# A change to a kernel

A Trainium2 kernel in Tile. Each change is traced through the code before it is run; then its result is given, and at the end why.

## The inputs

From the reference program:

~~~python
D_MODEL = 1024
BATCH = 1
SEQ = 256
DEPTH = 2
N_MIXERS = 2
HEAD_DIM = 64
N_HEADS = D_MODEL // HEAD_DIM
N_KV = 4
GQA = N_HEADS // N_KV
ROT_DIM = HEAD_DIM // 4
ROPE_THETA = 500000.0
NORM_EPS = 1e-6
Q_W = N_HEADS * HEAD_DIM
KV_W = N_KV * HEAD_DIM
CMP_LEN = 32
CMP_STRIDE = 16
CMP_HID = 4 * HEAD_DIM
SEL_BLOCK = 64
SEL_COUNT = 8
WINDOW = 256
NSA_Q_BLOCK = 32
NSA_IN = 2 * Q_W + 6 * KV_W + 3 * N_HEADS
MOBA_BLOCK = 256
MOBA_TOPK = 3
MOBA_Q_BLOCK = 8
MOBA_IN = 2 * Q_W + 2 * KV_W
N_A = (DEPTH + 1) // 2
N_B = DEPTH // 2
kernel_name = "nsa_moba_hybrid_adaln_trunk"
_drawn_inputs = setup_inputs
def setup_inputs(seed: int = 0) -> dict:
    key = jax.random.key(seed)
    ks = jax.random.split(key, 20)
    D = D_MODEL
    def nrm(k, shape, s):
        return jax.random.normal(k, shape, jnp.float32) * s
    x = nrm(ks[0], (BATCH, SEQ, D), 1.0)
    c = nrm(ks[1], (BATCH, D), 1.0)
    offset = jax.random.randint(ks[2], (BATCH, 1), 0, 4096, dtype=jnp.int32)
    positions = offset + jnp.arange(SEQ, dtype=jnp.int32)[None, :]
    return {
        "x": x,
        "c": c,
        "positions": positions,
        "norm_g": 1.0 + nrm(ks[3], (DEPTH, D), 0.02),
        "ada_w": nrm(ks[4], (DEPTH, D, 3 * D), 0.5 * D ** -0.5),
        "ada_b": nrm(ks[5], (DEPTH, 3 * D), 0.02),
        "nsa_w_in": nrm(ks[6], (N_A, D, NSA_IN), D ** -0.5),
        "nsa_w_out": nrm(ks[7], (N_A, Q_W, D), Q_W ** -0.5),
        "nsa_q_norm": 1.0 + nrm(ks[8], (N_A, HEAD_DIM), 0.02),
        "nsa_k_norm": 1.0 + nrm(ks[9], (N_A, 3, HEAD_DIM), 0.02),
        "nsa_cmp_pe": nrm(ks[10], (N_A, 2, CMP_LEN, HEAD_DIM), 0.1),
        "nsa_cmp_w1": nrm(ks[11], (N_A, 2, CMP_LEN * HEAD_DIM, CMP_HID), (CMP_LEN * HEAD_DIM) ** -0.5),
        "nsa_cmp_b1": nrm(ks[12], (N_A, 2, CMP_HID), 0.02),
        "nsa_cmp_w2": nrm(ks[13], (N_A, 2, CMP_HID, HEAD_DIM), CMP_HID ** -0.5),
        "nsa_gate_b": nrm(ks[14], (N_A, 3 * N_HEADS), 0.1),
        "moba_w_in": nrm(ks[15], (N_B, D, MOBA_IN), D ** -0.5),
        "moba_w_out": nrm(ks[16], (N_B, Q_W, D), Q_W ** -0.5),
        "moba_q_norm": 1.0 + nrm(ks[17], (N_B, HEAD_DIM), 0.02),
        "moba_k_norm": 1.0 + nrm(ks[18], (N_B, HEAD_DIM), 0.02),
    }
def setup_inputs(seed=0):
    import zlib
    import numpy as np
    out = dict(_drawn_inputs(seed))
    spreads = {}
    factors = {'norm_g': 8.0,
     'ada_b': 5.996,
     'nsa_q_norm': 8.0,
     'nsa_k_norm': 8.0,
     'nsa_cmp_pe': 8.0,
     'nsa_cmp_b1': 8.0,
     'nsa_gate_b': 8.0,
     'moba_q_norm': 8.0,
     'moba_k_norm': 8.0}
    for name, (base, spread) in spreads.items():
        noise = np.random.default_rng([zlib.crc32(name.encode()), seed]).standard_normal(out[name].shape)
        drawn = base * np.exp(spread * noise) if base else spread * noise
        out[name] = __import__('jax').numpy.asarray(drawn.astype(out[name].dtype))
    for name, factor in factors.items():
        out[name] = (out[name] * factor).astype(out[name].dtype)
    return out
~~~

## The kernel

This version passes the check below. Parts that the changes do not touch are left out, as marked.

~~~python
from contextlib import ExitStack, contextmanager, nullcontext
import concourse.bass as bass
import concourse.tile as tile
from concourse import mybir
from concourse._compat import with_exitstack
from concourse.masks import make_identity
from concourse.tensor_handle import PSumTensorHandle, SBTensorHandle
F32 = mybir.dt.float32
F32R = mybir.dt.float32r
BF16 = mybir.dt.bfloat16
I32 = mybir.dt.int32
AF = mybir.ActivationFunctionType
OP = mybir.AluOpType
AX = mybir.AxisListType
P = 128
S = 256
D = 1024
HEADS = 16
KVH = 4
HD = 64
EPS = 1e-6
MASKED = -2e38
INV_FREQ = [float(500000.0 ** (-j / 8.0)) for j in range(8)]
TWO_PI = (6.28125, 0.0019350051879882812, 3.019916050062982e-07)
ROUND = 12582912.0
SIN = [1.0, -1 / 6, 1 / 120, -1 / 5040, 1 / 362880, -1 / 39916800, 1 / 6227020800]
COS = [1.0, -1 / 2, 1 / 24, -1 / 720, 1 / 40320, -1 / 3628800, 1 / 479001600, -1 / 87178291200]
ROW_C, ROW_G, ROW_ADA, ROW_B1, ROW_PE, ROWS = 0, 8, 24, 72, 76, 108
TICK = 10240 / 3
DEEP = 2e4
TILED, LATER, PAUSE, SWITCH = -0.5, 0, 93.0, 440.0
SHORT_ROWS, SMALL, BEHIND, EARLY_RATE = 1.1, 7e4, 5500.0, 348.0
ISSUE, FIRST_BYTE, RATE, LANDED = 450.0, 1500.0, 315.0, 700.0
LATER_BY = [
    (109, 110, -64), (255, 255, 155), (307, 310, -51), (316, 317, -56), (330, 330, 298), (350, 350, 26),
    (404, 404, -523), (418, 418, -148), (458, 458, 188), (564, 564, 165), (575, 575, 105), (581, 582, 328),
    (590, 591, 340), (592, 593, 157), (642, 642, 137), (656, 657, -300), (670, 670, -135), (769, 769, -427),
    (773, 773, -171), (796, 796, -102), (826, 826, -43), (853, 856, -25), (880, 880, 210), (883, 884, -96),
    (886, 886, -96), (999, 999, -31), (1001, 1003, -92), (1004, 1005, -26), (1020, 1020, -107), (1027, 1027, 99),
    (1030, 1031, 164), (1042, 1042, -53), (1046, 1046, 311), (1085, 1085, -83), (1090, 1090, 40), (1112, 1116, -127),
    (1118, 1120, -96), (1122, 1125, -108), (1129, 1129, -284), (1268, 1268, -48), (1270, 1270, -191),
    (1294, 1294, -82), (1295, 1298, -309), (1301, 1302, -136), (1418, 1423, -294), (1823, 1826, -396),
    (1835, 1835, 117), (1848, 1848, 80), (1850, 1850, 121), (1865, 1865, 132), (1870, 1870, 104), (1917, 1917, 72),
    (1963, 1964, 313), (1970, 1970, -194), (1972, 1972, -191), (1989, 1989, 241), (2002, 2002, 64), (2014, 2014, 133),
    (2016, 2016, 149), (2083, 2083, 241), (2274, 2274, -138), (2279, 2279, -44), (2295, 2295, 224), (2479, 2479, 324),
]
SHIFT = {i: d for a, b, d in LATER_BY for i in range(a, b + 1)}
HOLD = {
    120: 16500, 167: 22100, 305: 52600, 312: 37600, 383: 32300, 385: 34800, 390: 48600, 395: 51100, 499: 79600,
    503: 79600, 951: 114700, 1239: 173400, 1371: 179400, 1543: 193600, 1558: 197000, 1625: 208400, 1715: 225000,
    1717: 227500, 1746: 205600, 2238: 273000,
}
class Tag:
    def __init__(self, name, pool, n, bufs, dtype, space):
        self.name, self.pool, self.n, self.bufs, self.dtype, self.space = name, pool, n, bufs, dtype, space
        self.tiles, self.slots = [], {}
        self.free = [(0.0, k) for k in range(bufs)]
        self.next = 0
class Plan:
    SEEN = {"T": 197.0, "A": 162.0, "V": 148.0, "G": 200.0, "S": 200.0}
    AHEAD = 250.0
    START = {"T": 1500.0, "A": 790.0, "V": 1500.0, "G": 5800.0, "S": 190.0}
    def __init__(self, nc):
        self.nc = nc
        self.engines = {"T": nc.tensor, "A": nc.scalar, "V": nc.vector, "G": nc.gpsimd, "S": nc.sync}
        self.ops, self.tags, self.tiles, self.history, self.masks = [], {}, {}, {}, {}
        self.level, self.open, self.count = 0, None, 0
        for e in self.engines:
            setattr(self, e, Proxy(self, e))
    def tag(self, name, pool, n, bufs, dtype=F32, space=bass.MemoryType.SB):
        self.tags[name] = Tag(name, pool, n, bufs, dtype, space)
    def tile(self, tag, *dims):
        t = self.tags[tag]
        self.count += 1
        name = f"{tag}.{self.count}"
        handle = (PSumTensorHandle if t.space == bass.MemoryType.PSUM else SBTensorHandle)(name, [P, t.n], t.dtype)
        size = 1
        for d in dims:
            size *= d
        assert size <= t.n, (tag, dims)
        self.tiles[name] = {"tag": t, "place": len(t.tiles), "left": 0, "slot": None, "end": 0.0}
        t.tiles.append(name)
        ap = handle.ap()[:, :size]
        if len(dims) > 1:
            letters = "abcdef"[:len(dims)]
            ap = ap.rearrange(f"p ({' '.join(letters)}) -> p {' '.join(letters)}", **dict(zip(letters, dims)))
        return ap
    @contextmanager
    def at(self, level):
        before, self.level = self.level, level
        yield
        self.level = before
    @contextmanager
    def group(self, *needs, after=()):
        self.open = self._new(None)
        self.open["needs"] |= {a.tensor.name for a in needs}
        self.open["deps"].update(after)
        yield self.open
        self.open = None
    def _new(self, engine):
        op = {"id": len(self.ops), "engine": engine, "calls": [], "deps": set(), "needs": set(), "cost": 0.0,
              "level": self.level, "end": None, "columns": 0.0}
        self.ops.append(op)
        return op
    def _mask(self, ap):
        key = (ap.offset, ap.ap, ap.tensor.name)
        if key not in self.masks:
            (row, rows), *free = ap.ap
            p0, off = divmod(ap.offset, row) if row else (0, ap.offset)
# ... lines 110 to 119 left out
    def _touch(self, op, ap, write):
        name = ap.tensor.name
        if name in self.tiles:
            op["needs"].add(name)
        p0, p1, m = self._mask(ap)
        psum = str(ap.space).endswith(bass.MemoryType.PSUM)
# ... lines 126 to 129 left out
        for entry in seen:
            other, w, q0, q1, k = entry
            hit = other != op["id"] and (write or w) and q0 < p1 and p0 < q1 and k & m
            if hit:
                op["deps"].add(other)
            if not (write and other != op["id"] and p0 <= q0 and q1 <= p1 and not k & ~m):
                keep.append(entry)
        keep.append((op["id"], write, p0, p1, m))
        self.history[name] = keep
    def record(self, engine, method, args, kw):
        op = self.open or self._new(engine)
        op["engine"] = op["engine"] or engine
        assert op["engine"] == engine
        aps = [a for a in list(args) + list(kw.values()) if isinstance(a, bass.AP)]
        outs = [aps[0]] + ([kw["accum_out"]] if "accum_out" in kw else [])
        for a in aps:
            if not any(a is o for o in outs):
                self._touch(op, a, False)
        for a in outs:
            self._touch(op, a, True)
        op["calls"].append((method, args, kw))
        op["cost"] += self._cost(engine, method, args, kw, aps)
        if "dma" in method:
            op["bytes"] = self.bytes
        if engine == "T":
            op["mode"] = (aps[1].shape[0], aps[1].shape[-1]) if "tile_position" in kw else None
        return op
    def _cost(self, engine, method, args, kw, aps):
        def free(a):
            n = 1
            for _, k in a.ap[1:]:
                n *= k
            return n
        if "dma" in method:
            self.bytes = free(aps[0]) * aps[0].shape[0] * 4
            if aps[1].shape[-1] <= 128 and self.bytes > 1e5:
                self.bytes *= SHORT_ROWS
            if self.bytes <= 1e5:
# ... lines 168 to 177 left out
                if "tile_position" in kw and m * rows <= 64 * P:
# ... lines 179 to 193 left out
    def _safe(tag, k):
        if k not in tag.known:
            held = tag.early | {k}
            end = max(tag.last[h] for h in held)
            tag.known[k] = all(
                sum(a not in held and a not in tag.done for a in tag.alive[b]) + len(held) <= tag.bufs
                for b in range(tag.next, len(tag.tiles)) if b not in held and b not in tag.given and tag.first[b] <= end)
        return tag.known[k]
    @staticmethod
    def _rank(op, e, mode):
        if e == "T" and op["level"] >= 0 and op["mode"] and mode:
            return TILED
        if e == "T" and op["mode"] and op["level"] > 0:
            return op["level"] + LATER
        return op["level"]
    def issue(self, opening=()):
        ops = self.ops
        after = [[] for _ in ops]
        first, last = {}, {}
        for op in ops:
            op["wait"] = len(op["deps"])
            for d in op["deps"]:
                after[d].append(op["id"])
# ... lines 217 to 249 left out
        tally, mode = {}, None
        ready = {e: [] for e in self.engines}
        for op in ops:
            op["at"], op["key"] = HOLD.get(op["id"], 0.0), op["id"] + SHIFT.get(op["id"], 0)
            if not op["wait"]:
                ready[op["engine"]].append(op)
        done = 0
        while done < len(ops):
# ... lines 258 to 350 left out
            for a in after[op["id"]]:
                b = ops[a]
                b["at"] = max(b["at"], end if e == b["engine"] == "T" else seen)
                b["wait"] -= 1
                if not b["wait"]:
                    ready[b["engine"]].append(b)
            for method, args, kw in op["calls"]:
# ... lines 358 to 361 left out
    def _real(self, a):
        if not isinstance(a, bass.AP) or a.tensor.name not in self.tiles:
            return a
        t = self.tiles[a.tensor.name]
        tag, k = t["tag"], t["slot"]
        if k not in tag.slots:
            pool = tag.pool() if callable(tag.pool) else tag.pool
            tag.slots[k] = pool.tile([P, tag.n], tag.dtype, name=f"{tag.name}_{k}", tag=f"{tag.name}_{k}", bufs=1)
        real = bass.AP(tag.slots[k].tensor, a.offset, a.ap)
        return real if a.dtype == tag.dtype else real.bitcast(a.dtype)
class Proxy:
    def __init__(self, plan, engine):
        self.plan, self.engine = plan, engine
    def __getattr__(self, method):
        return lambda *args, **kw: self.plan.record(self.engine, method, args, kw)
# ... lines 377 to 400 left out
):
    nc = tc.nc
    ctx.enter_context(tc.manual_schedule())
    const = ctx.enter_context(tc.tile_pool(name="const", bufs=1))
    work = ctx.enter_context(tc.tile_pool(name="work", bufs=1))
    psum = ctx.enter_context(tc.tile_pool(name="psum", bufs=1, space=bass.MemoryType.PSUM))
    plan = Plan(nc)
    T, A, V, G, Q = plan.T, plan.A, plan.V, plan.G, plan.S
    tile_of = plan.tile
    FIRST_OF_ALL, URGENT, CHAIN, FILL = -2, -1, 0, 1
    early = {"ctx": tc.tile_pool(name="early", bufs=1)}
    early["pool"] = early["ctx"].__enter__()
    late = {}
    def open_late():
        early["ctx"].__exit__(None, None, None)
        late["pool"] = ctx.enter_context(tc.tile_pool(name="attn", bufs=1))
    KP = 2
    W1_HOME = ("p", "zT")
    SPINS = 8
    START = [("s", 2, 2), ("k", 1), ("s", 4, 2), ("k", 2), ("s", 6, 2), ("k", 3)]
# ... lines 421 to 437 left out
    ATTN = {"qg": (1024, 5, F32R), "zT": (512, 4, F32), "p": (512, 6, F32),
# ... lines 439 to 441 left out
    def rows_of(ap, n):
        return bass.AP(tensor=ap.tensor, offset=ap.offset, ap=[[P, n], [1, P]])
    def row_to_all(ap, off, n):
        return bass.AP(tensor=ap.tensor, offset=ap.offset + off, ap=[[0, P], [1, n]])
    R = tile_of("y", P)[:ROWS - 8]
    RC = tile_of("rot", P)[0:8]
    ROWV = tile_of("y", 432)[0:1]
    PR = tile_of("rs2", 2, P)[0:2]
    X = const.tile([P, 2, D], F32, name="X")
    NB = tile_of("gate", 6, HD)
    GBIAS = const.tile([P, 48], F32, name="GBIAS")
    def row(ap, n):
        return bass.AP(tensor=ap.tensor, offset=ap.offset, ap=[[n, 1], [1, n]])
# ... lines 455 to 465 left out
        for at, ap, n in ((0, nsa_q_norm, 64), (64, nsa_k_norm, 192), (256, moba_q_norm, 64), (320, moba_k_norm, 64),
                          (384, nsa_gate_b, 48)):
            G.dma_start(ROWV[:, at:at + n], row(ap, n))
    identF = const.tile([P, P], F32, name="identF")
    make_identity(nc, identF)
    condz = const.tile([P, 8, 32], F32, name="condz")
    nc.gpsimd.memset(condz, 0.0)
    invf = const.tile([P, 8], F32, name="invf")
    for j in range(8):
        nc.gpsimd.memset(invf[:, j:j + 1], INV_FREQ[j])
    selP = const.tile([P, 2], F32, name="selP")
# ... lines 477 to 479 left out
    selC = const.tile([P, 2, KVH, 16], F32, name="selC")
# ... lines 481 to 484 left out
    def keep(sl, pattern, base):
        nc.gpsimd.affine_select(sl, sl, pattern=pattern, base=base, channel_multiplier=1,
                                compare_op=OP.is_ge, fill=MASKED)
    causal = const.tile([P, 3 * P], BF16, name="causal")
    nc.gpsimd.memset(causal, 0.0)
    keep(causal[:, P:2 * P], [[-1, P]], 0)
    maskC = const.tile([P, 2, 16], F32, name="maskC")
# ... lines 492 to 494 left out
    ones = const.tile([P, P], F32, name="ones")
    nc.gpsimd.memset(ones, 1.0)
    identR = const.tile([P, P], F32R, name="identR")
    V.tensor_copy(identR, identF)
    emask = const.tile([P, 2], F32, name="emask")
    V.tensor_reduce(emask, identF.rearrange("p (j e n) -> p e j n", e=2, n=16), axis=AX.XY, op=OP.add)
    RT = const.tile([P, ROWS], F32, name="RT")
    def columns(rows, at):
        n = rows.shape[0]
        t = tile_of("ps", 512)
        T.transpose(t[:, :n], rows, identF[:n, :n])
        V.tensor_copy(RT[:, at:at + n], t[:, :n])
    sg = const.tile([P, 8], F32, name="sg")
    half_c = RT[:, ROW_C:ROW_C + 8]
    with plan.at(FIRST_OF_ALL):
        t = tile_of("ps", 512)
# ... lines 511 to 514 left out
    spin = tile_of("ps", 512)
# ... lines 516 to 521 left out
        half, y, a = (s[:q, i, :n] for i in range(3))
# ... lines 523 to 532 left out
    def norm_rope(src, nm, nh, tabC, tabS, dst):
        q, n = src.shape[0], nm * nh
        def by(ap):
            return ap.rearrange("p (m h) d -> p m h d", m=nm)
        def tab(ap):
            return ap[:, :, None, :].to_broadcast([q, nm, nh, ap.shape[2]])
        A.activation(dst, src, AF.Square)
        ss = tile_of("ss", 16)[:q, :n]
        V.tensor_reduce(ss, dst, axis=AX.X, op=OP.add)
        r = rstd_of(ss, n, 1.0 / HD)
        whole = tabC.shape[2] == HD
# ... lines 544 to 550 left out
        V.tensor_mul(by(t[:, :, 8:16]), by(src[:, :, 0:8]), tab(tabS[:, :, 8:16]))
        if not whole:
            V.tensor_mul(by(dst[:, :, 0:16]), by(dst[:, :, 0:16]), tab(tabC))
        V.tensor_add(dst[:, :, 0:16], dst[:, :, 0:16], t)
    w_in, w_out = nsa_w_in[0], nsa_w_out[0]
    m_in, m_out = moba_w_in[0], moba_w_out[0]
    def load(src, tag="raw"):
        t = tile_of(tag, *src.shape[1:])
        with plan.at(CHAIN):
            Q.dma_start(t, src)
        return t
    def piece(w, kp, *cols, tag="raw"):
        t, at = tile_of(tag, KP, sum(n for _, n in cols)), 0
        with plan.at(CHAIN):
            for c0, n in cols:
                Q.dma_start(t[:, :, at:at + n],
                            w[kp * KP * P:(kp + 1) * KP * P, c0:c0 + n].rearrange("(k p) n -> p k n", p=P))
                at += n
        return t
    def parts_of(t, into=None):
        n = t.shape[2]
        hi, lo = into or (tile_of("hi", KP, n), tile_of("lo", KP, n))
        with plan.at(FILL):
            A.copy(hi, t)
            V.tensor_sub(lo, t, hi.bitcast(F32))
        return hi, lo
    def ada_piece(l, kk, c0, n, tag="raw"):
        step = 1024 // n
        return load(bass.AP(tensor=ada_w.tensor, offset=ada_w.offset + (l * D + kk * P) * 3 * D + c0,
                            ap=[[3 * D, P], [P * 3 * D, step], [1, n]]), tag)
    def ada_rows(l, cs, n, loaded=None):
        acc = tile_of("ps", 512)
        step = min(1024 // n, 4)
        level = plan.level if loaded else FILL
        for kk in range(8):
            if kk % step == 0:
                w = loaded[kk // step] if loaded else [ada_piece(l, kk, c0, n) for c0 in cs]
            run = max(step, 2) if n > P else 4
            if kk % run == run - 1:
                with plan.at(level), plan.group():
                    for k in range(kk - run + 1, kk + 1):
                        for s in range(2):
                            j = s * 2 + k % 2
                            T.matmul(acc[32 * j:32 * j + 32, :n], condz[:, k, :], w[s][:, k % step, :],
                                     start=(k < 2), stop=(k >= 6), tile_position=(0, 32 * j))
            if kk % step == step - 1 and kk < 7:
                yield
        g = tile_of("row", n)
# ... lines 599 to 603 left out
    AB = {l: const.tile([P, 2, 8], F32, name=f"AB{l}") for l in range(2)}
    def ada_ss(l, k0, nk, loaded=None):
        g = yield from ada_rows(l, (k0 * P, D + k0 * P), nk * P, loaded)
        t = tile_of("ps", 512)
        with plan.group():
            for q in range(nk):
                if l:
                    T.transpose(t[:, q * P:(q + 1) * P], g[:, q * P:(q + 1) * P], identF)
                else:
                    T.matmul(t[:, 2 * q:2 * q + 2], g[:, q * P:(q + 1) * P], selP, start=True, stop=True)
        if l:
            tv = tile_of("ss", nk, 2)
            V.tensor_reduce(tv, t[:, 0:nk * P].rearrange("p (q s h z) -> p q s h z", q=nk, s=2, h=2)[:, :, :, :, 0],
                            axis=AX.X, op=OP.add)
        else:
            tv = t[:, 0:2 * nk].rearrange("p (q s) -> p q s", s=2)
        b = ROW_ADA + 24 * l + k0
        a_, b_ = AB[l][:, 0, k0:k0 + nk], AB[l][:, 1, k0:k0 + nk]
        if nk == 1:
            V.tensor_scalar(a_, tv[:, :, 1], RT1[:, b + 8:b + 9], RT[:, ROW_G + 8 * l + k0:ROW_G + 8 * l + k0 + 1],
                            op0=OP.add, op1=OP.mult)
            V.tensor_add(b_, tv[:, :, 0], RT[:, b:b + nk])
            return
        V.tensor_add(a_, tv[:, :, 1], RT[:, b + 8:b + 8 + nk])
        V.scalar_tensor_tensor(a_, a_, 1.0, RT[:, ROW_G + 8 * l + k0:ROW_G + 8 * l + k0 + nk], op0=OP.add, op1=OP.mult)
        V.tensor_add(b_, tv[:, :, 0], RT[:, b:b + nk])
    def ada_all():
        acc = tile_of("ps", 512)
        for kk in range(8):
            w = [ada_piece(1, kk, c0, D)[:, 0] for c0 in (0, D)]
            with plan.at(FILL), plan.group():
                for s in range(2):
                    for h in range(2):
                        j = 2 * s + h
                        T.matmul(acc[32 * j:32 * j + 32], condz[:, kk], w[s][:, 512 * h:512 * h + 512],
                                 start=(kk == 0), stop=(kk == 7), tile_position=(0, 32 * j))
            if kk < 7:
                yield
        g = tile_of("row", 512)
        A.copy(g, acc)
        t = tile_of("ps", 512)
        with plan.group():
            for q in range(4):
                T.transpose(t[:, q * P:(q + 1) * P], g[:, q * P:(q + 1) * P], identF)
        tv = t.rearrange("p (q s h z) -> p s h q z", q=4, s=2, h=2)[:, :, :, :, 0]
        a_, b_ = (AB[1][:, s].rearrange("p (h q) -> p h q", h=2) for s in range(2))
        def rt(at):
            return RT[:, at:at + 8].rearrange("p (h q) -> p h q", h=2)
        V.tensor_add(a_, tv[:, 1], rt(ROW_ADA + 32))
        V.scalar_tensor_tensor(a_, a_, 1.0, rt(ROW_G + 8), op0=OP.add, op1=OP.mult)
        V.tensor_add(b_, tv[:, 0], rt(ROW_ADA + 24))
    gates_of = {}
    def ada_gate(l):
        gate = gates_of[l] = tile_of("gate", D)
        bias = bass.AP(tensor=ada_b.tensor, offset=ada_b.offset + l * 3 * D + 2 * D, ap=[[D, 1], [1, D]])
        G.memset(gate, 0.0)
        Q.dma_start(gate[0:1], bias)
        for kk in range(8):
            w = ada_piece(l, kk, 2 * D, D)[:, 0, :]
            with plan.at(FILL):
                V.scalar_tensor_tensor(gate, w, condz[:, kk, 0:1], gate, op0=OP.mult, op1=OP.add)
            yield
        for s in range(2):
            t = tile_of("ps", 512)
            with plan.at(FILL):
                T.matmul(t, ones, gate[:, s * 512:(s + 1) * 512], start=True, stop=True)
                A.copy(gate[:, s * 512:(s + 1) * 512], t)
    side = []
    def beside(n=1):
        for _ in range(n):
            while side and next(side[0], side) is side:
                side.pop(0)
    def at_once(steps):
        for _ in steps:
            pass
    HT = const.tile([P, 2, 8, S], F32R, name="HT")
    def h_parts(hv, k0, nk, t0, nt):
        sl = (slice(k0, k0 + nk), slice(t0, t0 + nt))
        hi, lo = HT[:, 0, sl[0], sl[1]], HT[:, 1, sl[0], sl[1]]
        A.copy(hi, hv)
        V.tensor_sub(lo, hv, hi.bitcast(F32))
    def affine(dst, src, l, kt, eng):
        a_, b_ = AB[l][:, 0, kt:kt + 1], AB[l][:, 1, kt:kt + 1]
        if eng is A:
            A.activation(dst, src, AF.Identity, bias=b_, scale=a_)
        else:
            V.tensor_scalar(dst, src, a_, b_, op0=OP.mult, op1=OP.add)
    def x_scaled(m):
        xs = tile_of("n_in", D)
        ss = tile_of("ss", 16)[:, 0:1]
        A.activation(xs, X[:, m, :], AF.Square, accum_out=ss)
        V.tensor_scalar_mul(xs, X[:, m, :], rstd_of(ss, 1, 1.0 / D))
        return xs
    def product(acc, kp, m, w, lhs, first=True):
        hi, lo = w
        n = hi.shape[2]
        for k in range(KP):
            kt = KP * kp + k
            with plan.at(FILL):
                for i, (a, b) in enumerate(((0, hi), (0, lo), (1, hi))):
                    T.matmul(acc[:, :n], lhs(a, kt, m), b[:, k, :],
                             start=(first and kt == 0 and i == 0), stop=(kt == 7 and i == 2), skip_group_check=True)
    def of_h(a, kt, m):
        return HT[:, a, kt, m * P:(m + 1) * P]
    def of_g(a, kt, m):
        return GT[kt][:, a, m * P:(m + 1) * P]
    M0_ALL = [(0, 0), (1, 0), (2, 0), (3, 0), (0, 1), (1, 1), (2, 1), (3, 1)]
    EVEN = [(0, 0), (0, 1), (1, 0), (1, 1), (2, 0), (2, 1), (3, 0), (3, 1)]
    M0_FIRST = [(0, 0), (1, 0), (2, 0), (0, 1), (1, 1), (2, 1), (3, 0), (3, 1)]
    M0_LAST = [(0, 0), (0, 1), (1, 0), (2, 0), (3, 0), (1, 1), (2, 1), (3, 1)]
    def chunk(w, cols, done, lhs=of_h, order=EVEN, spread=0, have=()):
        accs = [tile_of("acc", 512) for _ in range(2)]
        seen, count = dict(have), [0, 0]
        for kp, m in order:
            if kp not in seen:
                seen[kp] = parts_of(piece(w, kp, *cols))
                beside(spread)
            product(accs[m], kp, m, seen[kp], lhs)
            count[m] += 1
            if count[m] == 8 // KP:
                done(m, accs[m])
    def z_blocks(w, c0, out, home="acc"):
        accs = [tile_of(home, 2, S) for _ in range(2)]
        for kp in range(4):
            parts = parts_of(piece(w, kp, (c0, 512)))
            for k in range(KP):
                kt = KP * kp + k
                for b in range(4):
                    cols = slice(b * P, (b + 1) * P)
                    with plan.at(FILL):
                        for i, (a, part) in enumerate(((0, 0), (0, 1), (1, 0))):
                            T.matmul(accs[b // 2][:, b % 2], parts[part][:, k, cols], HT[:, a, kt, :],
                                     start=(kt == 0 and i == 0 and b % 2 == 0), stop=(kt == 7 and i == 2),
                                     skip_group_check=True)
            if kp < 3:
                yield
        for acc in accs:
            t, zT = tile_of("y", 2, S), tile_of("zT", 2, S)
            A.activation(t, acc, AF.Tanh, scale=0.5)
            V.scalar_tensor_tensor(zT, t, 1.0, acc, op0=OP.add, op1=OP.mult)
            out += [zT[:, 0], zT[:, 1]]
    def raw_part(dst, n):
        def done(m, acc):
            A.copy(dst[:, m, :], acc[:, 0:n])
        return done
    def make_k(raw_k, kinds, kt_view, offs):
        n = len(kinds)
        src = raw_k.rearrange("p c m (g d) -> p (c m g) d", d=HD)
        y = tile_of("n_out", 8 * n, HD)
# ... lines 753 to 759 left out
            t = tile_of("ps", 512)
# ... lines 761 to 776 left out
                t = tile_of("ps", 512)
# ... lines 778 to 782 left out
    def qt_tiles():
        return [tile_of("qg", 4, S) for g in range(KVH)]
    def scores(q, kt, g, k0, n, need):
        s = tile_of("ps", 2, 256)
        with plan.group(need):
            for e in range(2):
                T.matmul(s[:, e, 0:n], q[e], kt[:, 0, g, k0:k0 + n], start=(e == 0), stop=False)
                T.matmul(s[:, e, 0:n], q[e], kt[:, 1, g, k0:k0 + n], start=False, stop=(e == 1))
        return s
    def top(dst, src):
        V.tensor_reduce(dst, src, axis=AX.X, op=OP.max, negate=True)
    def masked_top(dst, src, neg, at):
        mask = causal[:, P - at:P - at + src.shape[-1]]
        V.tensor_tensor_reduce(dst, src, mask, -1.0, 3.0e38, op0=OP.add, op1=OP.min, accum_out=neg)
    def exps(dst, bias, total):
        A.activation(dst, dst, AF.Exp, bias=bias, scale=-1.0, accum_out=total)
    def inverse(sm):
        V.tensor_scalar_max(sm, sm, 1e-30)
        V.reciprocal(sm, sm)
    def p_transposed(block):
        pT = []
        for e in range(2):
            t = tile_of("ps", 512)
            with plan.group():
                for j in range(3):
                    T.transpose(t[:, j * P:(j + 1) * P], block(e, j), identF)
            s = tile_of("pT", 384)
            A.copy(s, t[:, 0:384])
            pT.append(s)
        return pT
    def values(o, parts, first):
        with nullcontext() if plan.open else plan.group():
            for n, (v, pT) in enumerate(parts):
                for e in range(2):
                    T.matmul(o[64 * e:64 * e + 64, 0:S], v[0], pT[e][:, 0:S], start=(first and n == 0), stop=False,
                             tile_position=(0, 64 * e))
                for e in range(2):
                    T.matmul(o[64 * e:64 * e + 64, P:S], v[1], pT[e][:, S:S + P], start=False,
                             stop=(n == len(parts) - 1), tile_position=(0, 64 * e))
    GT = {}
    def gated(i, o, zT):
        t = tile_of("g", S)
        V.scalar_tensor_tensor(t, zT, 0.5, o[:, :S], op0=OP.mult, op1=OP.mult)
        if i % 2 == 0:
            pair = tile_of("qg", 2, 2, S)
            GT[i], GT[i + 1] = pair[:, 0], pair[:, 1]
        A.copy(GT[i][:, 0, :], t)
        V.tensor_sub(GT[i][:, 1, :], t, GT[i][:, 0, :].bitcast(F32))
    def x_update(l, m, sl, acc):
        t = tile_of("y", sl.stop - sl.start)
        V.tensor_mul(t, acc, gates_of[l][:, sl])
        V.tensor_add(X[:, m, sl], X[:, m, sl], t)
    loaded, kv_w = {}, {}
    TABLES = 0
    R_AFTER = 0
    def load_stage(what, k0, nk=range(4)):
        if what == "s":
            n = nk * P
            loaded[k0] = [[ada_piece(0, kk, c0, n, "early") for c0 in (k0 * P, D + k0 * P)]
                          for kk in range(0, 8, 1024 // n)]
        else:
            for ci in nk:
                kv_w.setdefault(k0, []).append(piece(w_in, k0, FIRST[ci], tag="early"))
    FIRST = ((1024, 512), (1536, 512), (2048, 512), (0, 256))
    def load_columns(k):
        pieces = []
        for q in range(2):
            t = tile_of("early", 2, 4, P)
            pieces.append([t[:, 0], t[:, 1]])
            for s in range(2):
                with plan.at(CHAIN):
                    Q.dma_start(t[:, s], bass.AP(tensor=ada_w.tensor, offset=ada_w.offset + 4 * q * P * 3 * D + s * D + k * P,
                                                 ap=[[3 * D, P], [P * 3 * D, 4], [1, P]]))
        return pieces
    def load_rows(k):
        a, b = tile_of("early", 1024), tile_of("early", 768)
        rows = slice(k * P, (k + 1) * P)
        with plan.at(CHAIN):
            for c0 in (0, 512):
                Q.dma_start(a[:, c0:c0 + 512], w_in[rows, 1024 + c0:1536 + c0])
            Q.dma_start(b[:, 0:512], w_in[rows, 2048:2560])
            Q.dma_start(b[:, 512:768], w_in[rows, 0:256])
        return a, b
# ... lines 866 to 870 left out
    RT1 = const.tile([P, ROW_ADA + 16], F32, name="RT1")
    for m in range(2):
# ... lines 873 to 877 left out
        for q in range(2):
            sl = slice(512 * q, 512 * q + 512)
            t = tile_of("ps", 4, P)
            with plan.at(FILL if q else URGENT):
                if q:
                    A.activation(xm[:, sl], X[:, m, sl], AF.Copy, scale=r)
                else:
                    V.tensor_scalar_mul(xm[:, sl], X[:, m, sl], r)
# ... lines 886 to 888 left out
            evac.append((xT[q][:, 1 - q:, m * P:(m + 1) * P], t[:, 1 - q:]))
            if not q:
                first_t.append(t)
        if m == R_AFTER:
# ... lines 893 to 895 left out
    q_acc = tile_of("ps", 2, 256)
    kv_acc.append([q_acc[:, m] for m in range(2)])
    KTA = const.tile([P, 2, KVH, 528], F32R, name="KTA")
    VA = const.tile([P, 2, 2, 256], F32, name="VA")
    def tables():
        t = tile_of("ps", 512)
        T.matmul(t[:, 0:432], ones[0:1, :], ROWV, start=True, stop=True)
        V.tensor_copy(NB.rearrange("p a b -> p (a b)"), t[:, 0:384])
        V.tensor_copy(GBIAS, t[:, 384:432])
        V.tensor_copy(PR[:, 1], PR[:, 0].bitcast(I32))
        t = tile_of("ps", 512)
        T.transpose(t[:, 0:2], PR[:, 1], identF[:2, :2])
        posf = const.tile([P, 2], F32, name="posf")
        V.tensor_copy(posf, t[:, 0:2])
        rot = const.tile([P, 7, 2, 8], F32, name="rot")
        ang, turns, sq, sin_h, cos_h, t_a, t_b = (rot[:, i] for i in range(7))
        G.tensor_tensor(ang, posf[:, :, None].to_broadcast([P, 2, 8]),
                        invf[:, None, :].to_broadcast([P, 2, 8]), op=OP.mult)
        G.tensor_scalar(turns, ang, 0.15915494309189535, ROUND, op0=OP.mult, op1=OP.add)
        G.tensor_scalar_add(turns, turns, -ROUND)
        for w in TWO_PI:
# ... lines 917 to 920 left out
        for dst, coefs in ((sin_h, SIN), (cos_h, COS)):
            G.tensor_scalar(dst, sq, coefs[-1], coefs[-2], op0=OP.mult, op1=OP.add)
            for k in coefs[-3::-1]:
                G.tensor_mul(dst, dst, sq)
                G.tensor_scalar_add(dst, dst, k)
        G.tensor_mul(sin_h, sin_h, ang)
        TCS = const.tile([P, 2, 32], F32, name="TCS")
        sin_v, cos_v = TCS[:, :, 24:32], TCS[:, :, 0:8]
        G.tensor_mul(t_a, sin_h, sin_h)
        G.tensor_scalar(cos_v, t_a, -2.0, 1.0, op0=OP.mult, op1=OP.add)
        G.tensor_copy(TCS[:, :, 8:16], cos_v)
        G.tensor_mul(t_b, sin_h, cos_h)
# ... lines 933 to 938 left out
        NBc = const.tile([64, HD], F32, name="NBc")
        G.tensor_copy(NBc, NB[0:64, 1, :])
        TC = const.tile([P, 3, 2, HD], F32, name="TC")
        TR = const.tile([P, 6, 2, 16], F32, name="TR")
        TS = const.tile([P, 6, 2, 16], F32, name="TS")
# ... lines 944 to 951 left out
    def parts_2d(t, cuts, after=()):
        n = t.shape[1]
        hi, lo = tile_of("hi", n), tile_of("lo", n)
        for c0, c1 in zip(cuts, cuts[1:] + (n,)):
            with plan.at(FILL):
                A.copy(hi[:, c0:c1], t[:, c0:c1])
                with plan.group(after=after):
                    V.tensor_sub(lo[:, c0:c1], t[:, c0:c1], hi[:, c0:c1].bitcast(F32))
        return hi, lo
    for k in range(2):
        with plan.at(URGENT if k else FIRST_OF_ALL):
            at_once(ada_ss(0, k, 1, lead_s[k]))
        known = [plan.ops[-1]["id"]] if not k else ()
        if not k:
            for dst, src in evac:
                with plan.at(FILL), plan.group(after=known):
# ... lines 968 to 977 left out
        a, b = lead_w[k]
        w = [(p, sl) for p, cuts in ((parts_2d(a, (0, 512) if not k else (0,), known), (0, 512, 1024)), (parts_2d(b, (0,)), (0, 512, 768)))
             for sl in (slice(c0, c1) for c0, c1 in zip(cuts, cuts[1:]))]
        for m in range(2):
            for ci, ((hi, lo), sl) in enumerate(w):
                acc = kv_acc[ci][m]
                with plan.at(FILL):
                    for i, (half, part) in enumerate(((0, hi), (0, lo), (1, hi))):
                        T.matmul(acc, HT[:, half, k, m * P:(m + 1) * P], part[:, sl],
                                 start=(k == 0 and i == 0 and (ci < 3 or m == 0)), stop=False, skip_group_check=True)
    for at, (what, k0, *rest) in enumerate(START):
        load_stage(what, k0, *rest)
# ... lines 990 to 1009 left out
    KC = [[tile_of("zT", KVH, 2 * HD) for m in range(2)] for kv in range(2)]
    for ci in (1, 2, 0):
        for m in range(2):
            acc = kv_acc[ci][m]
            if ci == 0:
                for kv in range(2):
                    src = acc[:, 256 * kv:256 * kv + 256].rearrange("p (g d) -> p g d", d=HD)
                    A.copy(KC[kv][m].rearrange("p g (a d) -> p g a d", a=2),
                           src[:, :, None, :].to_broadcast([P, KVH, 2, HD]))
            else:
# ... lines 1020 to 1022 left out
    def FLAT_A(m, e, kh):
        return e == 0
    FLAT = [[tile_of("p", 8, KVH, 16) for kh in range(2)] for kv in range(2)]
    for kv in range(2):
        for kh in range(2):
            at = ROW_PE + 16 * kv + 8 * kh
            V.tensor_copy(FLAT[kv][kh][:, :, :, 15], RT[:, at:at + 8][:, :, None].to_broadcast([P, 8, KVH]))
    for kv in range(2):
        for m in range(2):
            t = tile_of("ps", 512)
            with plan.group():
                for g in range(KVH):
                    T.transpose(t[:, g * P:(g + 1) * P], KC[kv][m][:, g, :], identF)
            tv = t.rearrange("p (g u r e) -> p e r g u", g=KVH, r=8, e=2)
            for e in range(2):
                ps = slice(64 * e, 64 * e + 64)
                for kh in range(2):
                    u0, n0 = (0, 8 * m) if kh == 0 else ((1, 0) if m == 0 else (0, 7))
                    nu = 15 - n0 if n0 else 8 - u0
                    to, of = FLAT[kv][kh][ps, :, :, n0:n0 + nu], tv[ps, e, :, :, u0:u0 + nu]
                    A.copy(to, of) if FLAT_A(m, e, kh) else V.tensor_copy(to, of)
    def cmp_steps(hid):
        for kq in range(4):
            w1 = [[load(bass.AP(tensor=nsa_cmp_w1.tensor, offset=nsa_cmp_w1.offset + (kv * 2048 + kq * 512 + k * P) * 256,
                                ap=[[256, P], [P * 256, 2], [1, 256]]), W1_HOME[k // 2]) for kv in range(2)] for k in (0, 2)]
            with plan.at(FILL), plan.group():
                for k in range(4):
                    for kv in range(2):
                        T.matmul(hid[64 * kv:64 * kv + 64, 0:256],
                                 FLAT[kv][kq // 2][:, 4 * (kq % 2) + k].rearrange("p g n -> p (g n)"), w1[k // 2][kv][:, k % 2, :],
                                 start=(kq == 0 and k == 0), stop=(kq == 3 and k == 3), tile_position=(0, 64 * kv))
            if kq < 3:
                yield
    hid = tile_of("ps", 512)
    side += [cmp_steps(hid), ada_all(), ada_gate(0)]
    QT = qt_tiles()
    gates = const.tile([P, 2, HEADS, 3], F32, name="gates")
    def q_and_gates(m, acc):
        A.copy(raw_q[:, m, 256:512], acc[:, 0:256])
        gl = tile_of("tiny", HEADS, 3)
        glf = gl.rearrange("p h i -> p (h i)")
        V.tensor_add(glf, acc[:, 256:304], GBIAS)
        A.activation(glf, glf, AF.Tanh, scale=0.5)
        V.tensor_scalar(gates[:, m, :, 0:2], gl[:, :, 0:3:2], 0.5, 0.5, op0=OP.mult, op1=OP.add)
        V.tensor_scalar(gates[:, m, :, 2], gl[:, :, 1], 0.5, 0.5, op0=OP.mult, op1=OP.add)
    chunk(w_in, ((256, 256), (2560, 48)), q_and_gates, spread=1)
    make_q(raw_q, 0, QT, 0)
    hidS = tile_of("g", 256)
    A.copy(hidS, hid[:, 0:256])
    hidT = tile_of("ps", 2, 2, 64)
    with plan.group():
        for cc in range(2):
            T.transpose(hidT[:, cc].rearrange("p v n -> p (v n)"), hidS[:, cc * P:(cc + 1) * P], identF)
    u = tile_of("pcT", 2, 2, 64)
    w2 = tile_of("pc", 2, 2, HD)
    Q.dma_start(w2, nsa_cmp_w2[0].rearrange("v (c p) d -> p v c d", p=P))
    b1 = RT[:, ROW_B1:ROW_B1 + 4].rearrange("p (v c) -> p c v", v=2)
    bias1 = tile_of("tiny", 2, 2)
# ... lines 1081 to 1084 left out
    V.tensor_mul(s1, uf, uf)
    V.tensor_scalar(s1, s1, 0.044715, 1.0, op0=OP.mult, op1=OP.add)
    V.tensor_mul(s1, s1, uf)
    A.activation(s1, s1, AF.Tanh, scale=0.7978845608028654)
    V.tensor_scalar(s1, s1, 0.5, 0.5, op0=OP.mult, op1=OP.add)
    V.tensor_mul(uf, uf, s1)
    cmp_ps = tile_of("ps", 512)
# ... lines 1092 to 1097 left out
    kcm = const.tile([64, 96], F32, name="kcm")
    V.tensor_copy(kcm, cmp_ps[0:64, 0:96])
    TCc = const.tile([64, HD], F32, name="TCc")
    TSc = const.tile([64, 16], F32, name="TSc")
# ... lines 1102 to 1105 left out
    kcy = const.tile([64, 1, HD], F32, name="kcy")
    norm_rope(kcm[:, None, 0:64], 1, 1, TCc[:, None, :], TSc[:, None, :], kcy)
    kcs = tile_of("n_parts", 1, 2, 2, HD)[0:64]
    both = kcy[:, :, None, :].to_broadcast([64, 1, 2, HD])
    V.tensor_copy(kcs[:, :, 0], both)
    V.tensor_sub(kcs[:, :, 1], both, kcs[:, :, 0].bitcast(F32))
    tk = tile_of("ps", 512)
    with plan.group():
# ... lines 1114 to 1117 left out
    vb = tile_of("ps", 512)
    Vbd = const.tile([P, 2, P], F32, name="Vbd")
    for hf in range(2):
        for cc in range(2):
            uv = tile_of("pc", 2, 4, 16)
            V.tensor_copy(uv, u[:, cc, 1, 32 * hf:32 * hf + 32].rearrange("p (g n) -> p g n", g=2)[:, :, None, :]
                          .to_broadcast([P, 2, 4, 16]))
            T.matmul(vb[:, hf * HD:(hf + 1) * HD], uv.rearrange("p g r n -> p (g r n)"), w2[:, 1, cc, :],
                     start=(cc == 0), stop=(cc == 1))
        V.tensor_mul(Vbd[:, hf].rearrange("p (e d) -> p e d", e=2),
                     vb[:, None, hf * HD:(hf + 1) * HD].to_broadcast([P, 2, HD]),
                     emask[:, :, None].to_broadcast([P, 2, HD]))
    raw_q = tile_of("n_in", 2, 512)
# ... lines 1131 to 1135 left out
    z_later = z_blocks(w_in, 3120, zT)
    pcT, ov = {}, {}
    def compressed(hf):
        s = tile_of("ps", 2, 8, 2, 16)
        pc = tile_of("pc", 2, 8, 16)
        with plan.group(pc):
            for m in range(2):
                for h in range(8):
                    g = 2 * hf + h // 4
                    T.matmul(s[:, m, h], QT[g][:, h % 4, m * P:(m + 1) * P], KTA[:, :, g, 512:528],
                             start=(m == 0 and h == 0), stop=(m == 1 and h == 7))
        neg, sm = tile_of("tiny", 2, 8), tile_of("tiny", 2, 8)
        V.tensor_add(pc, s[:, :, :, 1], maskC[:, :, None, :].to_broadcast([P, 2, 8, 16]))
# ... lines 1149 to 1152 left out
        A.activation(pc, pc, AF.Exp)
        V.tensor_reduce(sm, pc, axis=AX.X, op=OP.add)
        inverse(sm)
        V.tensor_mul(sm, sm, gates[:, :, 8 * hf:8 * hf + 8, 0])
        V.tensor_mul(pc, pc, sm[:, :, :, None].to_broadcast([P, 2, 8, 16]))
        t = tile_of("ps", 512)
        with plan.group():
            for m in range(2):
                T.transpose(t[:, m * P:(m + 1) * P], pc[:, m].rearrange("p h n -> p (h n)"), identF)
        pcT[hf] = tile_of("pcT", S)
        A.copy(pcT[hf], t[:, 0:S])
    def pair_a(i):
        g, hf, j_ = i // 2, i // 4, i % 4
        ps = []
        neg, sm = tile_of("tiny", 2, 2, 2), tile_of("tiny", 2, 2, 2)
        for m, r, k0, at in ((0, None, 128, 0), (1, 1, 256, P), (1, 0, 0, 0)):
# ... lines 1169 to 1174 left out
                    j = b if m == 0 else r
                    masked_top(p[:, e, b], s[:, e, b], neg[:, m, e, j:j + 1], at)
            for e in range(2):
                for b in range(nb):
                    j = b if m == 0 else r
                    exps(p[:, e, b], neg[:, m, e, j:j + 1], sm[:, m, e, j:j + 1])
            ps.append(p)
        smf = sm.rearrange("p m e r -> p (m e r)")
        V.reciprocal(smf, smf)
        for m in range(2):
            V.scalar_tensor_tensor(sm[:, m], sm[:, m], 1e30, gates[:, m, 2 * i:2 * i + 2, 1:3], op0=OP.min, op1=OP.mult)
        V.tensor_mul(ps[0], ps[0], sm[:, 0, :, :, None].to_broadcast([P, 2, 2, P]))
        for r in (1, 0):
            p = ps[2 - r]
            for e in range(2):
                V.tensor_scalar_mul(p[:, e, 0], p[:, e, 0], sm[:, 1, e, r:r + 1])
        p0, p1 = ps[0], (ps[2], ps[1])
        pT = []
        for r in (1, 0):
            def block(e, b):
                if b == 0:
                    return p0[:, e, r]
                k = (b - 1) if r == 1 else (2 - b)
                return p1[r][:, e, 0, k * P:(k + 1) * P]
            pT.insert(0, p_transposed(block))
        if j_ % 2 == 0:
            with plan.group():
                for j in range(j_, j_ + 2):
                    ov[hf, j] = tile_of("ps", 512)
                    T.matmul(ov[hf, j][:, 0:S], Vbd[32 * j:32 * j + 32, hf], pcT[hf][32 * j:32 * j + 32],
                             start=True, stop=False, tile_position=(32 * j, 0))
        o = ov[hf, j_]
        vs = slice(g * HD, (g + 1) * HD)
        values(o, [([VA[:, m, 1 - r, vs] for m in range(2)], pT[r]) for r in (1, 0)], False)
        gated(i, o, zT[i])
    for i in range(8):
        if i % 4 == 0:
            compressed(i // 4)
        pair_a(i)
        next(z_later, None)
        beside(3 if i < 6 else 1)
    squares = [tile_of("ss", 16) for m in range(2)]
    def x_part(l, m, sl, acc):
        x_update(l, m, sl, acc)
        k = sl.start // 256
        A.activation(tile_of("y", sl.stop - sl.start), X[:, m, sl], AF.Square, accum_out=squares[m][:, k:k + 1])
    def next_h(m):
        ss, xs = squares[m], tile_of("n_in", D)
        V.tensor_add(ss[:, 4:5], ss[:, 0:1], ss[:, 2:3])
        if m in FINE:
            V.tensor_add(ss[:, 4:5], ss[:, 4:5], ss[:, 3:4])
        r = rstd_of(ss[:, 4:5], 1, 1.0 / D)
        hv = tile_of("n_out", 8, P)
        for q in range(4):
            sl = slice(256 * q, 256 * q + 256)
            if q:
                A.activation(xs[:, sl], X[:, m, sl], AF.Copy, scale=r)
            else:
                V.tensor_scalar_mul(xs[:, sl], X[:, m, sl], r)
            t = tile_of("ps", 2, P)
# ... lines 1235 to 1240 left out
    def out_products(w, done, fine, between=None):
        accs = {}
        for ch in range(2):
            for m in range(2):
                halves = 2 if ch and m in fine else 1
                n = 512 // halves
                accs[m, ch] = [(slice(n * h, n * h + n), tile_of("ps" if ch else "acc", n)) for h in range(halves)]
        ws = {}
        for kps, m in (((0,), 0), ((0,), 1), ((1,), 0), ((1,), 1), ((2, 3), 0), ((2, 3), 1)):
            if kps == (2, 3) and m == 1 and between:
                between()
            for ch in range(2):
                for kp in kps:
                    if (kp, ch) not in ws:
                        ws[kp, ch] = parts_of(piece(w, kp, (512 * ch, 512)))
                for sl, acc in accs[m, ch]:
# ... lines 1257 to 1260 left out
    FINE = (0,)
    def done_a(m, sl, acc):
        with plan.at(URGENT if m else FIRST_OF_ALL):
            x_part(0, m, sl, acc)
            if sl.stop == D:
                next_h(m)
    KTF = KTA.rearrange("p a g k -> p (a g k)")[:, 0:4096].rearrange("p (s k n) -> p s k n", s=4, k=KP)
    KVB = ((1024, 512),)
    at_hand = {}
    def first_parts():
        homes = [(KTF[:, 0], KTF[:, 1]), (KTF[:, 2], KTF[:, 3]),
                 (tile_of("n_parts", KP, 512), tile_of("n_parts", KP, 512)),
                 (tile_of("qg", KP, 512), tile_of("qg", KP, 512))]
        for kp in range(4):
            at_hand[kp] = parts_of(piece(m_in, kp, *KVB), homes[kp])
    out_products(w_out, done_a, FINE, first_parts)
    assert not side
    KTB = KTA.rearrange("p a g k -> p (a g k)")[:, 0:2048].rearrange("p (a g k) -> p a g k", a=2, g=KVH)
    VB = VA.rearrange("p m r v -> p (m r v)")[:, 0:512].rearrange("p (m v) -> p m v", m=2)
    raw_k = tile_of("n_in", 1, 2, 256)
    def kvb_done(m, acc):
        A.copy(raw_k[:, 0, m, :], acc[:, 0:256])
        A.copy(VB[:, m, :], acc[:, 256:512])
    chunk(m_in, KVB, kvb_done, order=M0_ALL, have=at_hand)
    make_k(raw_k, (5,), KTB, (0, P))
    QT = qt_tiles()
# ... lines 1287 to 1314 left out
    def values_b(pairs):
        os = [tile_of("ps", 512) for _ in pairs]
        with plan.group():
            for o, (i, pT) in zip(os, pairs):
                values(o, [([VB[:, m, i // 2 * HD:(i // 2 + 1) * HD] for m in range(2)], pT)], True)
        for o, (i, _) in zip(os, pairs):
            gated(i, o, zT[i])
# ... lines 1322 to 1328 left out
    def done_b(m, sl, acc):
        x_update(1, m, sl, acc)
        Q.dma_start(out[0, m * P:(m + 1) * P, sl], X[:, m, sl])
    out_products(m_out, done_b, (1,))
    t_end = plan.issue([(list(ATTN), ["early"], open_late)])
_INS = ['x', 'c', 'positions', 'norm_g', 'ada_w', 'ada_b', 'nsa_w_in', 'nsa_w_out', 'nsa_q_norm', 'nsa_k_norm',
        'nsa_cmp_pe', 'nsa_cmp_w1', 'nsa_cmp_b1', 'nsa_cmp_w2', 'nsa_gate_b',
        'moba_w_in', 'moba_w_out', 'moba_q_norm', 'moba_k_norm']
_OUTS = [((1, 256, 1024), 'float32')]
def kernel(**inputs):
# ... lines 1339 to 1345 left out
    for name in _INS:
        a = _np.ascontiguousarray(inputs[name])
        arrays[f"in_{name}_dram"] = a
        args.append(nc.dram_tensor(f"in_{name}_dram", a.shape, _mybir.dt.from_np(a.dtype), kind="ExternalInput").ap())
    for i, (shape, dtype) in enumerate(_OUTS):
        dt = _mybir.dt.from_np(_np.dtype(dtype))
        args.append(nc.dram_tensor(f"out_{i}_dram", shape, dt, kind="ExternalOutput").ap())
# ... lines 1353 to 1357 left out
~~~

## The check

Each version is built for the chip and then run in the instruction-level simulator with its race detector on. The run must end, and the outputs must be finite and agree with the reference within bounds. A version can fail by a data race, a semaphore race, a deadlock, NaN or inf, wrong values, a read of memory that it has not written, or a refusal by the build. The simulator fills memory that was never written with NaN and refuses most reads of bytes that still belong to an earlier tile. Tile gives a tile its slot at its first write; tiles of one tag take their slots in the order in which the code first writes them, while other ready work may be reordered; a deadlock over slots is found when the kernel is built.

## Change 1, to the kernel above

~~~diff
--- before.py
+++ after.py
@@ -810,15 +810,17 @@
             A.copy(s, t[:, 0:384])
             pT.append(s)
         return pT
-    def values(o, parts, first):
+    def values(o, parts, first, last=True):
         with nullcontext() if plan.open else plan.group():
             for n, (v, pT) in enumerate(parts):
-                for e in range(2):
-                    T.matmul(o[64 * e:64 * e + 64, 0:S], v[0], pT[e][:, 0:S], start=(first and n == 0), stop=False,
-                             tile_position=(0, 64 * e))
-                for e in range(2):
-                    T.matmul(o[64 * e:64 * e + 64, P:S], v[1], pT[e][:, S:S + P], start=False,
-                             stop=(n == len(parts) - 1), tile_position=(0, 64 * e))
+                for j in range(4):
+                    T.matmul(o[32 * j:32 * j + 32, 0:S], v[0][:, j % 2 * 32:j % 2 * 32 + 32], pT[j // 2][:, 0:S],
+                             start=(first and n == 0), stop=False, tile_position=(0, 32 * j),
+                             skip_group_check=not first)
+                for j in range(4):
+                    T.matmul(o[32 * j:32 * j + 32, P:S], v[1][:, j % 2 * 32:j % 2 * 32 + 32], pT[j // 2][:, S:S + P],
+                             start=False, stop=(last and n == len(parts) - 1), tile_position=(0, 32 * j),
+                             skip_group_check=not first)
     GT = {}
     def gated(i, o, zT):
         t = tile_of("g", S)
@@ -1047,10 +1049,11 @@
                                 ap=[[256, P], [P * 256, 2], [1, 256]]), W1_HOME[k // 2]) for kv in range(2)] for k in (0, 2)]
             with plan.at(FILL), plan.group():
                 for k in range(4):
-                    for kv in range(2):
-                        T.matmul(hid[64 * kv:64 * kv + 64, 0:256],
-                                 FLAT[kv][kq // 2][:, 4 * (kq % 2) + k].rearrange("p g n -> p (g n)"), w1[k // 2][kv][:, k % 2, :],
-                                 start=(kq == 0 and k == 0), stop=(kq == 3 and k == 3), tile_position=(0, 64 * kv))
+                    for j in range(4):
+                        kv, half = divmod(j, 2)
+                        flat = FLAT[kv][kq // 2][:, 4 * (kq % 2) + k].rearrange("p g n -> p (g n)")
+                        T.matmul(hid[32 * j:32 * j + 32, 0:256], flat[:, 32 * half:32 * half + 32], w1[k // 2][kv][:, k % 2, :],
+                                 start=(kq == 0 and k == 0), stop=(kq == 3 and k == 3), tile_position=(0, 32 * j))
             if kq < 3:
                 yield
     hid = tile_of("ps", 512)
@@ -1199,10 +1202,11 @@
             pT.insert(0, p_transposed(block))
         if j_ % 2 == 0:
             with plan.group():
+                both = tile_of("ps", 2, S)
                 for j in range(j_, j_ + 2):
-                    ov[hf, j] = tile_of("ps", 512)
-                    T.matmul(ov[hf, j][:, 0:S], Vbd[32 * j:32 * j + 32, hf], pcT[hf][32 * j:32 * j + 32],
-                             start=True, stop=False, tile_position=(32 * j, 0))
+                    ov[hf, j] = both[:, j - j_]
+                    T.matmul(ov[hf, j], Vbd[32 * j:32 * j + 32, hf], pcT[hf][32 * j:32 * j + 32],
+                             start=(j == j_), stop=False, tile_position=(32 * j, 0), skip_group_check=True)
         o = ov[hf, j_]
         vs = slice(g * HD, (g + 1) * HD)
         values(o, [([VA[:, m, 1 - r, vs] for m in range(2)], pT[r]) for r in (1, 0)], False)
~~~

### Trace

1. The hunks in order.
- Hunk 1, `values`: gains `last=True`; each pair of 64-column matmuls becomes four 32-column matmuls at `tile_position=(0, 32 * j)`, with `skip_group_check=not first`. Touches `o` (tag `ps`), `VA`/`VB`, `pT`.
- Hunk 2, `cmp_steps`: two 64-column matmuls per `k` become four 32-column ones. Touches `hid` (tag `ps`), `FLAT`, `w1`.
- Hunk 3, `pair_a`: the two `ov` tiles become the halves of one tile `both = tile_of("ps", 2, S)`; `start=(j == j_)`; `tile_position=(32 * j, 0)` stays.

2. Hunk 1, indices. `v[0]` is `VA[:, m, 1 - r, vs]`, shape [128, 64].
- j=0: columns 0:32 of `v`, `pT[0]`, partitions 0-31.
- j=1: columns 32:64, `pT[0]`, partitions 32-63.
- j=2: columns 0:32, `pT[1]`, partitions 64-95.
- j=3: columns 32:64, `pT[1]`, partitions 96-127.
Is the mapping the old one? Partition 64e+d held head e, dimension d; now 32j+d' with e = j//2 and d = 32(j%2)+d' gives the same partition. The output start equals the column tile, as the Trainium skill, "TensorE: Matmul & The Clock Gate", requires. `pT` has 384 columns and `S:S + P` is 256:384, inside the tile.

3. Hunk 1, flags in `values_b`. `first=True`, one part. Each of the four first matmuls carries `start=True` and writes one quadrant, so each clears only its own quadrant of the bank and sets columns 0:256. The second four add onto columns 128:256 with `start=False`. Each `o` is its own `ps` tile. No caller passes `last`, so `stop` is as before. The group check stays on here and sees one start and one stop per quadrant. The sums are unchanged.

4. Hunk 2, indices and flags. `FLAT[kv][kh]` is [128, 8, 4, 16]; `flat` is [128, 64]; `half` picks columns 0:32 or 32:64. j=0,1 give kv=0 on partitions 0-63, j=2,3 give kv=1 on 64-127, the layout `hidT` expects. At kq=0, k=0 all four quadrants get `start=True`; at kq=3, k=3 all get `stop=True`; kq=1 and 2 add. All tiles have row position 0, so these are column tiles on disjoint partitions of one bank. `hid` is written in columns 0:256 on all 128 partitions before `A.copy(hidS, hid[:, 0:256])`. This hunk is sound on the printed lines.

5. The schedule tables. `HOLD` and `SHIFT` are keyed by op id. `record` takes `self.open or self._new(engine)`, so the extra matmuls join their open group and create no new ids. `op["mode"]` changes; `_cost` and the body of `issue` are left out, so the new order cannot be formed. `tile_of` inside the group registers a tile only; `_touch` adds it to `needs`. Demand on tag `ps` falls from two tiles to one per pair of `i`, held until `gated(i + 1)`. No added pressure on slots shows.

6. Hunk 3, layout. `both` is [128, 2, 256] fp32: 512 × 4 = 2048 bytes per partition, exactly one bank. `ov[hf, j_]` is bytes 0-1023, `ov[hf, j_ + 1]` is bytes 1024-2047. Each matmul has `Vbd[32 * j:32 * j + 32, hf]` of shape [32, 128] as the stationary operand, so K=32, M=128, and the output covers all four quadrants.
- i=0: hf=0, j_=0: row tiles 0 and 32.
- i=2: j_=2: row tiles 64 and 96.
- i=6: hf=1, j_=2: row tiles 64 and 96 again.
- Odd i issue nothing here and read `ov[hf, j_]` from the trip before.

7. Hunk 3, written-bits. Does the second half add onto stale data without `start`? The first matmul (`start=True`) clears the bits of the whole bank on all four quadrants and sets columns 0:256. The second (`start=False`) finds columns 256:512 clear and overwrites. `values(..., False)` then never starts: for i=0 it adds onto columns 0:256, for i=1 onto 256:512, where the bits are set. No later `start` touches that bank while `both` lives. If the two writes land one after the other, the sums are right. `gated` reads `o[:, :S]`, 256 columns, all written.

8. Hunk 3, VectorE against TensorE in the shared bank. `gated(i)` reads columns 0:256 on VectorE through `V.scalar_tensor_tensor(t, zT, 0.5, o[:, :S], ...)`, while `values` of i+1 writes columns 256:512 of the same bank and quadrants. Different bytes, same bank: is that ordered? Both accesses fall in one real tile from `tag.pool`, and Tile serializes two different engines on one bank within a tensor. The PSUM lines of `_touch` are left out, but Tile's own wait does not rest on them. The waits follow issue order, so they add delay and no cycle. Ordered by Tile.

9. Hunk 3, TensorE against TensorE. The two matmuls of the loop `for j in range(j_, j_ + 2)` sit in one `plan.group()`, so `issue` emits them back to back from `op["calls"]`. They use different row tiles, `(32 * j_, 0)` and `(32 * j_ + 32, 0)`. Before the change each had its own `tile_of("ps", 512)`, hence its own bank; that separation is what the hunk removes. What keeps them apart now?
- The Trainium skill, "TensorE: Matmul & The Clock Gate", states that matmuls start and end in program order, yet matmuls on different row groups run concurrently, starting about 4 ns apart. Program order therefore leaves their 256-column streams overlapping.
- The Trainium skill, "PSUM — Partial Sum Buffer", states that different row tiles cannot access one bank at the same time, that software must synchronise them, and that two such writes into one bank × quadrant raise the collision error from 4 fp32 columns up. Here each has 256 columns on the same four quadrants.
- Tile gives two TensorE instructions queue order only, with no semaphore, and that order does not suffice across row tiles.
- In the plan, `hit = other != op["id"] and ...` excludes calls of the same op, so no dependency arises there either.
- `skip_group_check=True` by its name concerns the accumulation group, and it adds no wait.
Nothing orders the two writes. The conflict occurs at i=0, 2, 4 and 6, on every schedule, since the pair is always adjacent.

10. Weighing. Hunks 1 and 2 keep layout and flags, the written-bits of hunk 3 give right sums, and the cross-engine bank sharing is ordered by Tile. The one fault is the pair of row-tiled matmuls writing one PSUM bank with no wait, first met at i=0 after `compressed(0)`. No printed line gives grounds for a refusal by the build: operands, tile positions and sizes are legal. The forecast is a PSUM bank conflict reported by the race detector at the second matmul into `both`.

Verdict before the run: it fails with a data race (chance of passing: 10 in 100).

### Result

The version failed with a data race.

~~~text
PsumBankConflict: PSUM bank conflict (core 0): PE WRITE(ps_3_207) and the earlier PE WRITE(ps_3_207) both use PSUM bank 3, partitions 0-31, and nothing orders them: the earlier instruction is PE instruction #720 and engine PE is only synchronized with PE instructions through #707. PSUM collision: two Tensor Engine matmuls from different row tiles (stationary operands at SBUF partitions 0 and 32, tiling mode 32x128) write the same PSUM bank quadrant (partitions 0-127 and 0-127) without ordering. The PE array runs different row tiles of one tiling mode concurrently; on trn2 this is NRT error 1004 (PSUM_COLLISION) at 4 or more fp32 columns per matmul and silently wrong sums at 1-2 columns.
Prior Instruction I-1486 :  PE Matmult wait:S[Activation_49]>=126 out=[dt.float32@ps_3_207_set:[[512, 128], [1, 256]]] in=[dt.float32@pcT_1_1465_set:[[256, 32], [1, 256]], dt.float32@Vbd_132_set:[[256, 32], [1, 128]]] start_tensor_calc=True stop_tensor_calc=False tile_size=(32, 128) tile_position=(0, 0) 
Current Instruction I-1487 :  PE Matmult out=[dt.float32@ps_3_207_set+256:[[512, 128], [1, 256]]] in=[dt.float32@pcT_1_1465_set+8192:[[256, 32], [1, 256]], dt.float32@Vbd_132_set+8192:[[256, 32], [1, 128]]] start_tensor_calc=False stop_tensor_calc=False tile_size=(32, 128) tile_position=(32, 0) 
~~~

## Trying a fix

Step 9 found this. The message's PE #720 (I-1486) and I-1487 are the matmuls for j=0 and j=1: row tiles 0 and 32 fill `ps_3_207` columns 0:256 and 256:512, while PE is synchronized only through #707. The repair must put a cross-engine wait between them.

~~~diff
--- before.py
+++ after.py
@@ -1202,14 +1202,20 @@
             pT.insert(0, p_transposed(block))
         if j_ % 2 == 0:
-            with plan.group():
-                both = tile_of("ps", 2, S)
-                for j in range(j_, j_ + 2):
-                    ov[hf, j] = both[:, j - j_]
-                    T.matmul(ov[hf, j], Vbd[32 * j:32 * j + 32, hf], pcT[hf][32 * j:32 * j + 32],
-                             start=(j == j_), stop=False, tile_position=(32 * j, 0), skip_group_check=True)
+            both = tile_of("ps", 2, S)
+            for j in range(j_, j_ + 2):
+                ov[hf, j] = both[:, j - j_]
         o = ov[hf, j_]
         vs = slice(g * HD, (g + 1) * HD)
-        values(o, [([VA[:, m, 1 - r, vs] for m in range(2)], pT[r]) for r in (1, 0)], False)
+        def seed():
+            T.matmul(o, Vbd[32 * j_:32 * j_ + 32, hf], pcT[hf][32 * j_:32 * j_ + 32],
+                     start=(j_ % 2 == 0), stop=False, tile_position=(32 * j_, 0), skip_group_check=True)
+        if j_ % 2 == 0:
+            seed()
+        with plan.group(after=(ov["read"],) if j_ % 2 else ()):
+            if j_ % 2:
+                seed()
+            values(o, [([VA[:, m, 1 - r, vs] for m in range(2)], pT[r]) for r in (1, 0)], False)
         gated(i, o, zT[i])
+        ov["read"] = plan.ops[-3]["id"]
     for i in range(8):
         if i % 4 == 0:
~~~

The odd head's row-tiled matmul now follows the VectorE read in the even head's `gated`. That read waits for the even matmuls, and Tile makes the odd write wait for it in the shared bank. The odd half still finds clear bits. Seeding inside the odd values group keeps every op id, so `HOLD` and `SHIFT` still match. The left-out scheduler, a longer life of `pcT` and an unreached fault in the 32-column matmuls remain risks, smaller than the case for passing. Chance of passing: 80 in 100.

The patched version passed the check.

The run confirms that the shared tile works once the odd head's seed follows the even head's read; the patched version was not run on a chip. It cures the fault and gives up the overlap of the two row-tiled matmuls. "The repair must put a cross-engine wait between them" is too narrow: separate banks would also do. Hunks 1 and 2 had no run of their own: beside the argument of steps 2 to 4, only the combined run speaks for them.

## Why change 1 failed

The rule that decides the case stands in the PSUM page cited in step 9: different row tiles must not write one bank × quadrant at the same time, and software must synchronise them. Before the change, each output had its own `tile_of("ps", 512)`, and two live PSUM tiles never share a bank.

A chip would be harmed too: the message gives the collision error 1004 from 4 fp32 columns per matmul up, and these matmuls write 256 (not run on a chip).

The trace in hindsight. Step 9 decided it, on the layout counted in step 6. Steps 5 and 8 touched left-out lines (`_cost`, `issue`, `_touch`). The failing version was built and reached the simulator, which bears out step 10's finding of no grounds for a refusal. That run stopped before the sums of steps 3, 4 and 7 and the VectorE ordering of step 8 came to a result. The patched version passed with the shared bank and hunks 1 and 2 in place, which agrees with those steps, though its own order differs from the one that they traced.

To carry over. When a change packs two matmul outputs into one PSUM tile, compare the row part of their `tile_position`: if it differs, both run in one tiling mode and they write the same quadrants of one bank, disjoint columns and TensorE queue order do not keep them apart, so look for separate banks or for a wait or an explicit drain that orders the second after the first.
